# A change to a kernel

A Trainium2 kernel in raw Bass. Each change is traced through the code before it is run; then its result is given, and at the end why.

## The inputs

From the reference program:

~~~python
D_MODEL = 1024
BATCH = 1
SEQ = 1024
DEPTH = 2
DEC_BATCH = 8
DEC_SEQ = 4
PAST_LEN = 2048
PAGE_SIZE = 128
HEAD_DIM = 64
A_HEADS = 8
A_WIDTH = A_HEADS * HEAD_DIM
A_PATTERNS = ((128, 1), (512, 4), (2048, 16))
A_WIN_MAX = 2048
B_HEADS = 4
B_DK = 64
B_DV = 128
B_WIDTH = B_HEADS * B_DV
B_CHUNK = 128
ROPE_BASE = 10000.0
GN_EPS = 1e-5
C_HEADS = 16
C_KV_HEADS = 2
C_WIDTH = C_HEADS * HEAD_DIM
C_KV_WIDTH = C_KV_HEADS * HEAD_DIM
CMP_LEN = 32
CMP_STRIDE = 16
CMP_HIDDEN = 256
SEL_BLOCK = 64
SEL_TOPK = 16
SEL_FORCE = 1e9
C_WINDOW = 512
Q_BLOCK = 128
N_EVEN = (DEPTH + 1) // 2
N_ODD = DEPTH // 2
EVEN_SPLITS = (A_WIDTH, A_WIDTH, A_WIDTH, A_WIDTH, B_HEADS * B_DK, B_HEADS * B_DK, B_WIDTH, B_WIDTH)
D_IN_EVEN = 4 * A_WIDTH + 2 * B_HEADS * B_DK + 2 * B_WIDTH
D_MIX_EVEN = A_WIDTH + B_WIDTH
ODD_SPLITS = (C_WIDTH, C_KV_WIDTH, C_KV_WIDTH, C_KV_WIDTH, C_KV_WIDTH, C_KV_WIDTH, C_KV_WIDTH, 3 * C_HEADS, C_WIDTH)
D_MIX_ODD = C_WIDTH
RMS_EPS = 1e-6
~~~

The reference program's inputs, by name, type and shape:

~~~text
x_prompt: float32 [1, 1024, 1024]
x_sample: float32 [8, 4, 1024]
cache_a_k: float32 [1, 8, 2048, 8, 64]
cache_a_v: float32 [1, 8, 2048, 8, 64]
state_ret: float32 [1, 8, 4, 64, 128]
cache_c_kcmp: float32 [1, 160, 128, 2, 64]
cache_c_vcmp: float32 [1, 160, 128, 2, 64]
cache_c_ksel: float32 [1, 160, 128, 2, 64]
cache_c_vsel: float32 [1, 160, 128, 2, 64]
cache_c_kwin: float32 [1, 8, 512, 2, 64]
cache_c_vwin: float32 [1, 8, 512, 2, 64]
page_table: int32 [8, 16]
even_norm: float32 [1, 1024]
even_w_in: float32 [1, 1024, 3584]
even_w_out: float32 [1, 1024, 1024]
odd_norm: float32 [1, 1024]
odd_w_in: float32 [1, 1024, 2864]
odd_w_out: float32 [1, 1024, 1024]
cmp_pos_k: float32 [1, 32, 64]
cmp_w1_k: float32 [1, 2048, 256]
cmp_w2_k: float32 [1, 256, 64]
cmp_pos_v: float32 [1, 32, 64]
cmp_w1_v: float32 [1, 2048, 256]
cmp_w2_v: float32 [1, 256, 64]
final_norm: float32 [1024]
~~~

## The kernel

This version passes the check below. Parts that the changes do not touch are left out, as marked.

~~~python
import itertools
import concourse.bass as bass
from concourse import mybir
import numpy as np
import math
from contextlib import ExitStack
F32 = mybir.dt.float32
BF16 = mybir.dt.bfloat16
F32R = mybir.dt.float32r
I32 = mybir.dt.int32
ALU = mybir.AluOpType
ACT = mybir.ActivationFunctionType
AX = mybir.AxisListType.X
P = 128
D = 1024
T = 1024
NT = T // P
NB, NJ = 8, 4
NS = NB * NJ
ROWS = T + NS
HD = 64
# ... lines 22 to 29 left out
KD = D // P
CUT_AFTER = 5
BH, BDV = 4, 128
NPC = T // 16
NCB = NPC - 1
# ... lines 35 to 39 left out
def _constants():
# ... lines 41 to 45 left out
        at = sum(x.shape[1] for x in parts)
# ... lines 47 to 49 left out
        at = sum(x.shape[1] for x in parts)
# ... lines 51 to 63 left out
    t, c = np.arange(NT)[None, :, None], np.arange(NCB)[None, None, :]
# ... lines 65 to 97 left out
    new = np.arange(NS)[None, :]
    put("asbias", np.concatenate([np.concatenate([past, np.where(new // NJ == 4 * quad + sample, many(j - new % NJ), BIG)], axis=1)
# ... lines 100 to 131 left out
    for at, num in enumerate(nums):
# ... lines 133 to 163 left out
class FirstPair:
    def __init__(self, nc, ctx, constants, h, turned):
        def sem(nm):
            return ctx.semaphore(f"pair_{nm}")
        self.turned = turned
# ... lines 169 to 175 left out
        self.w1 = ctx.enter_context(nc.sbuf_tensor("cmp_w1_1", [P, 16, CH], F32))
# ... lines 177 to 182 left out
def project(nc, constants, src, w, n_cols, dst, gain, pair, holder):
# ... lines 184 to 200 left out
    def turned_place(t):
        block, half = divmod(t, 2)
        return pair.turned[block * P:(block + 1) * P, half * 512:(half + 1) * 512]
    with Phase(nc, holder) as ctx:
        def sb(nm, shape, dt=F32):
            return ctx.enter_context(nc.sbuf_tensor(f"{name}_{nm}", shape, dt))
        def sem(nm):
            return ctx.semaphore(f"{name}_{nm}")
# ... lines 209 to 222 left out
        loaded, squares, roots, inverses, rows_ready, turned, yT_written, y_high = (
            [sem(f"{n}{b}") for b in range(2)] for n in "loaded squares roots inverses rows_ready turned yT_written y_high".split())
# ... lines 225 to 237 left out
        with nc.Block() as block:
            @block.sync
            def _(sp):
# ... lines 241 to 254 left out
                def load_side(s):
                    q, k = divmod(s, KD)
# ... lines 257 to 407 left out
            def _(pe):
# ... lines 409 to 429 left out
                def products_turned(i, t):
                    b, u = out_buffer(i, t)
                    pe.wait_ge(evacuated[b], u)
                    block, half = divmod(t, 2)
# ... lines 434 to 441 left out
                def side_step(s):
                    q, k = divmod(s, KD)
# ... lines 444 to 466 left out
def project_out(nc, ident, src, w, dst, gates, residual, gain, following=None, norm_to=None, early=None, quad=None, first=None, holder=None):
# ... lines 468 to 476 left out
    comp = None
    if following is not None:
        w_next, next_cols, dst_next, turned_next, comp = following
# ... lines 480 to 489 left out
    if following is not None:
# ... lines 491 to 502 left out
    with Phase(nc, holder) as ctx:
        def sb(nm, shape, dt=F32):
            return ctx.enter_context(nc.sbuf_tensor(f"{name}_{nm}", shape, dt))
        def sem(nm):
            return ctx.semaphore(f"{name}_{nm}")
# ... lines 508 to 544 left out
        turned, y_high, yT_written = ([sem(f"{n}{b}") for b in range(2)] for n in "turned y_high yT_written".split())
# ... lines 546 to 580 left out
        def turn_of(t, second):
            r = t + (NT + 1 if second else 0)
            return r % 2, r // 2 - (0 if early is None else NT // 2)
        def split_of(t, second):
            r = t + (NT + 1 if second else 0)
# ... lines 586 to 589 left out
        def turned_place(p, t):
            what, i, c0, width = passes[p]
            block, half = divmod(t, 2)
# ... lines 593 to 617 left out
        with nc.Block() as block:
            @block.sync
            def _(sp):
# ... lines 621 to 644 left out
                def load_side(s):
                    q, k = divmod(s, KD)
# ... lines 647 to 683 left out
                def load_compressor(m):
# ... lines 685 to 698 left out
                    for g2 in range(2):
                        sp.dma_start(comp.w2k[:, :, g2, g2 * HD:(g2 + 1) * HD], comp.w2_of[0].rearrange("(c f) d -> f c d", f=P)).then_inc(w2_in, 16)
# ... lines 701 to 777 left out
            def _(act):
# ... lines 779 to 801 left out
                def evacuate(t, second):
                    b, u = turn_of(t, second)
# ... lines 804 to 893 left out
            def _(dve):
# ... lines 895 to 914 left out
                def y_low_part(t, second):
                    b, u = turn_of(t, second)
                    col = slice(t * P, (t + 1) * P)
                    dve.wait_ge(y_high[b], u + 1 if not second else NT // 2 + t // 2 + 1)
# ... lines 919 to 930 left out
                def sample_rows_turned(second):
                    b, u = turn_of(NT, second)
                    dve.wait_ge(turned[b], u + 1)
                    if second:
# ... lines 935 to 997 left out
                if comp is not None:
                    nc.vector.memset(ones[:, :], 1.0)
                    nc.vector.memset(comp.w2k[:, :, :, :], 0.0).then_inc(w2_zeroed, 1)
# ... lines 1001 to 1071 left out
            def _(pe):
                def turn(t, n, second):
                    b, u = turn_of(t, second)
# ... lines 1075 to 1077 left out
                    fr = z[:, t % 2, :] if second else x_of(t)
# ... lines 1079 to 1100 left out
                def products_turned(p, t):
                    b, u = out_buffer(p, t)
                    pe.wait_ge(evacuated[b], evacuations(number(p, t) - 3))
                    block, half = divmod(t, 2)
# ... lines 1105 to 1112 left out
                def side_step(s):
                    q, k = divmod(s, KD)
# ... lines 1115 to 1123 left out
                def y_ready(t, second):
                    b, u = split_of(t, second)
# ... lines 1126 to 1167 left out
class SparseLoads:
    def __init__(self, nc, ctx, constants, h, turned, mix_s, comp):
        def sb(nm, shape):
            return ctx.enter_context(nc.sbuf_tensor(nm, shape, F32))
        def sem(nm):
            return ctx.semaphore(f"sparse_{nm}")
        self.hp, self.turned, self.mix_s = h[0].rearrange("(t p) c -> p t c", p=P), turned, mix_s
        over_rows = sb("ss_pieces1", [P, 2, 16, HD])
        self.c_all = sb("ss_c_in", [P, 2, 16, P])
        self.c_in = [self.c_all[:, a, :, :] for a in range(2)]
        self.pieces = [sb("ss_pieces0", [P, 2, 16, HD]), over_rows]
        self.ks_in = sb("ss_ks_in", [P, 2, 16, P])
        self.o = sb("ss_o", [2 * 64, HD])
        self.o_stored = ctx.semaphore("ss_stored")
        self.gathered = {(n, a): ctx.semaphore(f"ss_gathered_{n}{a}") for n in ("c", "ks", "vs") for a in range(2)}
# ... lines 1183 to 1188 stand in the diff
    def store_pair(self, sp, p):
        for a in range(2):
            n = 2 * p + a
            for g in range(2):
                for j in range(NJ):
                    at = a * 64 + g * 32 + j * 8
                    sp.dma_start(self.mix_s[n * NJ + j, g * 512:(g + 1) * 512].rearrange("(r d) -> r d", d=HD),
                                 self.o[at:at + 8, :]).then_inc(self.o_stored, 16)
    def store_last_pair(self, sp):
        self.store_pair(sp, NB // 2 - 1)
    def load_keys(self, sp):
        for m, kcol in enumerate((KS, KW)):
            for g in range(2):
                for dup in range(2):
# ... lines 1203 to 1208 stand in the diff
class GatedRows:
    def gate(self, act, t):
        act.wait_ge(self.z_in[t], 16 * (len(self.gates) - 1))
        self.nc.scalar.activation(self.z[:, t, :], self.z[:, t, :], ACT.Silu).then_inc(self.gated[t], 1)
    def multiply(self, dve, t, right):
        dve.wait_ge(self.gated[t], 1)
        dve.wait_ge(self.x_in[t], 16)
        self.nc.vector.tensor_tensor(self.x[:, t, 0:512], self.x[:, t, 0:512], self.z[:, t, 0:512], ALU.mult)
        self.nc.vector.tensor_tensor(self.x[:, t, 512:D], right, self.z[:, t, 512:D], ALU.mult).then_inc(self.rows_ready[t], 1)
class OutLoads:
    def __init__(self, nc, ctx, comp, before, src, w, gates, order):
        def sem(nm):
            return ctx.semaphore(f"x2_{nm}")
        self.w, self.order, self.turned = w, order, before.turned
# ... lines 1223 to 1247 left out
    def load_gates(self, sp, g):
        i, half = divmod(g, 2)
# ... lines 1250 to 1253 left out
def attend_prompt(nc, constants, kind, h, mix, n_pairs, stores, kcmp=None, vcmp=None, next_loads=None, opening=None, out_loads=None, outer=None, holder=None):
# ... lines 1255 to 1271 left out
    for i in range(n_pairs):
        for half in range(2):
# ... lines 1274 to 1287 left out
            for c0 in range(0, len(slots), 4):
                pieces = []
                for x, (u, br, a, s0, blocks) in enumerate(slots[c0:c0 + 4]):
                    w = NCB if blocks is None else P
# ... lines 1292 to 1328 left out
    def end_of(segs, br):
        s0, blocks = next(x[1:3] for x in segs if x[0] == br)
        return s0 + (NCB if blocks is None else P * len(blocks))
# ... lines 1332 to 1385 left out
    def turned_after(what, x):
        return turned_of[what, x]
    with Phase(nc, holder) as ctx:
        def sb(name, shape, dt=F32):
            return ctx.enter_context(nc.sbuf_tensor(f"{kind}_{name}", shape, dt))
        def sem(name):
            return ctx.semaphore(f"{kind}_{name}")
        if sparse:
            con, con_in = opening.con, opening.con_in
        else:
            con, con_in = outer.pair.con, outer.pair.con_in
        qT = opening.qT if sparse else [outer.pair.qT, sb("qT1", [P, T])]
# ... lines 1398 to 1402 left out
        lsum = [sb(f"lsum{b}", [P, NC]) for b in range(UB)]
        coef_all = sb("coef", [P, N_COEF, NC])
        coef = [coef_all[:, b, :] for b in range(N_COEF)]
        if not sparse:
            oT = [outer.z[:, 0, b * 512:(b + 1) * 512] for b in range(2)]
            o_sb = [outer.z[:, 1, b * 512:(b + 1) * 512].rearrange("p (t c) -> p t c", t=4) for b in range(2)]
        if sparse:
# ... lines 1410 to 1416 stand in the diff
            v_loaded = outer.pair.v_loaded
            kT = [sb(f"kT{b}", [P, T]) for b in range(2)]
            v_sb = [outer.pair.v, sb("v1", [P, NT, P])]
        ring = [ctx.enter_context(nc.psum_tensor(f"{kind}_ps{b}", [P, 512], F32)) for b in range(RING)]
# ... lines 1421 to 1427 stand in the diff
        turned, bank_free = sem("turned"), [sem(f"bank_free{b}") for b in range(RING)]
        used, acc_taken = [sem("used0"), sem("used1")], sem("acc_taken")
        landing, out_done = (out_loads if sparse else outer).landing, sem("out_done")
        stored, rows_stored = landing.stored[0:-1], landing.stored[-1]
        last_group = len(units) // 4 - 1
        hp = h[0].rearrange("(t p) c -> p t c", p=P)
        def row_of(e, a, b, blocks):
            return pr[:, e, a:b] if blocks is not None else pr[:, 0, a + e * NCB:b + e * NCB]
# ... lines 1436 to 1466 left out
        def take(eng, what, x):
            eng.wait_ge(turned, turned_after(what, x))
# ... lines 1469 to 1482 left out
                by = coef_all[:, c0:c0 + 4, :].rearrange("p u e -> p (u e)").unsqueeze(2).broadcast_to([P, 8, HD])
                ins = nc.vector.tensor_tensor(to.rearrange("p (n d) -> p n d", d=HD), src.rearrange("p (n d) -> p n d", d=HD), by, ALU.mult)
                ins.then_inc(out_done if x == last_group else bank_free[entry_of[what, x] % RING], 1)
                return
            ins = nc.scalar.copy(to, src) if by_act(what, x) else nc.vector.tensor_copy(to, src)
            ins.then_inc(bank_free[entry_of[what, x] % RING], 1)
        with nc.Block() as block:
# ... lines 1490 to 1498 stand in the diff
                        sp.dma_start(vc_all[e * NCB:(e + 1) * NCB, e, :, :].rearrange("c g d -> c (g d)"), vcmp).then_inc(vc_loaded, 16)
                    opening.store_last_pair(sp)
                    out_loads.load_weights(sp)
                    for g in range(Z_RING):
                        out_loads.load_gates(sp, g)
                else:
                    outer.pair.landing.wait(sp)
# ... lines 1506 to 1513 left out
                for i in range(n_pairs) if sparse else []:
                    if i + 2 < n_pairs:
                        for e in range(2):
                            sp.wait_ge(scores[e], pair_first[i + 1])
                        opening.load_pair(sp, i + 2)
# ... lines 1519 to 1522 left out
                for g in range(len(units) // 4) if not sparse else []:
                    i = (g + 1) // 2
                    if (g == 0 or g % 2 == 1) and i + 2 < n_pairs:
                        sp.wait_ge(turned, turned_after("prep", ("k", i, 1)))
# ... lines 1527 to 1533 left out
                    if g % 2 == 0 and g // 2 + 2 < n_pairs:
                        for e in range(2):
                            sp.wait_ge(scores[e], pair_first[g // 2 + 1])
# ... lines 1537 to 1550 left out
                if sparse:
                    sp.wait_ge(opening.o_stored, 256 * (NB // 2))
            @block.tensor
            def _(pe):
# ... lines 1555 to 1574 left out
                def front_chunk(c):
# ... lines 1576 to 1586 left out
                    for x, (u, br, a, b, s0, blocks, o) in enumerate(pieces):
                        t = units[u][1]
                        for e in range(2):
                            half = slice(e * HD, (e + 1) * HD)
                            if blocks is None:
                                rhs = kc_all[half, g, a - s0:b - s0]
# ... lines 1593 to 1596 left out
                            if x == len(pieces) - 1:
                                ins.then_inc(scores[e], 1)
# ... lines 1599 to 1644 left out
                if sparse:
# ... lines 1646 to 1648 left out
                    pe.wait_ge(c_loaded, 64)
# ... lines 1650 to 1662 left out
            def _(act):
                def exp_unit(u):
                    for br, s0, blocks in units[u][3]:
                        w = NCB if blocks is None else P * len(blocks)
# ... lines 1667 to 1675 left out
                if sparse:
                    act.wait_ge(gate_loaded, 16)
# ... lines 1678 to 1688 left out
            def _(dve):
# ... lines 1690 to 1692 left out
                def mask_chunk(c):
                    for x, (u, br, a, b, s0, blocks, o) in enumerate(chunks[c][2]):
                        t, segs = units[u][1], units[u][3]
                        if follows[c, o] is not None:
                            dve.wait_ge(turned, turned_after("turn", (follows[c, o], 1)))
# ... lines 1698 to 1704 left out
                        for e in range(2):
                            if x == 0:
                                dve.wait_ge(scores[e], c + 1)
# ... lines 1708 to 1720 left out
                def take_acc(g):
                    for e in range(2):
                        dve.wait_ge(used[e], last_chunk[4 * g + 3] + 1)
                    if sparse:
                        i, half = divmod(g, 2)
                        dve.wait_ge(out_loads.z_in[g % Z_RING], 64 * (g // Z_RING + 1))
                        if i == 4 and half == 0:
                            dve.wait_ge(turned, turned_after("kv", (1, 1, 1)))
# ... lines 1729 to 1731 left out
                    if g >= 2:
                        dve.wait_ge(turned, turned_after("out", g - 2))
# ... lines 1734 to 1761 left out
            def _(pool):
                if sparse:
                    nc.gpsimd.memset(vc_all[:, :, :, :], 0.0).then_inc(zeroed, 1)
                    for s0 in fresh:
                        nc.gpsimd.memset(pr[:, 0, s0 + 2 * NCB:s0 + P], 0.0)
                for u, (i, t, at, segs) in enumerate(units if sparse else []):
# ... lines 1768 to 1770 left out
                    for br, s0, blocks in segs:
                        w = NCB if blocks is None else P * len(blocks)
# ... lines 1773 to 1787 left out
        def sem(nm):
            return ctx.semaphore(f"first_{nm}")
# ... lines 1790 to 1802 left out
        at = 0
# ... lines 1804 to 1813 left out
class EvenLoads:
    def __init__(self, nc, ctx, constants, h, cache_k, cache_v, trig, first):
        def sb(nm, shape):
            return ctx.enter_context(nc.sbuf_tensor(f"ev_{nm}", shape, F32))
        def sem(nm):
            return ctx.semaphore(f"ev_{nm}")
# ... lines 1820 to 1836 left out
        half = STR // 2
# ... lines 1838 to 1866 left out
def rest_of_even(nc, ctx, loads, quad, first, h, state_in, mix, trig, state_p, state_s):
# ... lines 1868 to 1888 left out
    for hh in range(BH):
# ... lines 1890 to 1893 left out
    def turned_after(*x):
        return entry_of[x] + 1
    def v_steps(q, u):
        return 4 * q + u + 1
    def sb(nm, shape, dt=F32):
        return ctx.enter_context(nc.sbuf_tensor(f"ev_{nm}", shape, dt))
    def sem(nm):
        return ctx.semaphore(f"ev_{nm}")
# ... lines 1902 to 1934 left out
    zeroed, q_zero, turned, bank_free = sem("zeroed"), sem("q_zero"), sem("turned"), [sem("bank_free0"), sem("bank_free1")]
    new_turned, new_taken = sem("new_turned"), sem("new_taken")
    scored, masked, probs, inverse, v_done, part_ready, d_ready = (
        sem(n) for n in "scored masked probs inverse v_done part_ready d_ready".split())
# ... lines 1939 to 1942 left out
        sem(n) for n in "r_turned r_copied a_raw a_ready o_raw u_raw o_copied stats st_new".split())
    d_step, var_ready, root_ready, coef_ready, normed, normed_dve, r_stored, c_stored = (
        sem(n) for n in "d_step var_ready root_ready coef_ready normed normed_dve r_stored c_stored".split())
    xs_in, sts_in, s_ready, sx_turned, sx_copied, q_masked, sa_raw, sa_ready, so_raw, so_copied = (
        sem(n) for n in "xs_in sts_in s_ready sx_turned sx_copied q_masked sa_raw sa_ready so_raw so_copied".split())
    svar_ready, sroot_ready, scoef_ready, s_normed, s_stored = (
        sem(n) for n in "svar_ready sroot_ready scoef_ready s_normed s_stored".split())
    def load_unit(sp, n):
        last_what, lq, lu = UNITS[n - N_RING]
        if last_what == "k":
            sp.wait_ge(turned, turned_after("k", 8 * lq + 2 * lu + 1, 3))
# ... lines 1954 to 1962 left out
    def take_k(eng, copy, s, a):
# ... lines 1964 to 1966 left out
        eng.wait_ge(turned, turned_after("k", s, a))
# ... lines 1968 to 1970 left out
    def take_p(eng, copy, q, n):
        nb, nu = bank("p", q, n)
        eng.wait_ge(turned, turned_after("p", q, n))
# ... lines 1974 to 1981 left out
    with nc.Block() as block:
# ... lines 1983 to 2020 left out
        def _(pool):
# ... lines 2022 to 2073 left out
            nc.gpsimd.memset(k_zero[:, :, :, :], 0.0).then_inc(zeroed, 1)
            pool.wait_ge(zeroed, 1)
# ... lines 2076 to 2084 left out
        def _(pe):
# ... lines 2086 to 2100 left out
            def turn_k(s, a):
                q, g = divmod(s, 8)
# ... lines 2103 to 2109 left out
            def scores(s):
                q, g = divmod(s, 8)
# ... lines 2112 to 2176 left out
            def chunk_out(i):
# ... lines 2178 to 2181 left out
                else:
                    pe.wait_ge(zeroed, 1)
# ... lines 2184 to 2229 left out
            for s in range(STEPS):
# ... lines 2231 to 2236 left out
                if s:
                    scores(s - 1)
# ... lines 2239 to 2251 left out
            scores(STEPS - 1)
# ... lines 2253 to 2272 left out
        def _(act):
            def chunk_copies(i):
# ... lines 2275 to 2277 left out
                else:
                    act.wait_ge(zeroed, 1)
# ... lines 2280 to 2341 left out
        def _(dve):
# ... lines 2343 to 2384 left out
            def mask_scores(q):
                dve.wait_ge(scored, 9 * (q + 1))
                if q:
                    dve.wait_ge(turned, turned_after("p", q - 1, 2))
# ... lines 2389 to 2411 left out
            def sample_states(hhs):
                for hh in hhs:
                    nb, nu = bank("state", hh)
                    dve.wait_ge(turned, turned_after("state", hh))
# ... lines 2416 to 2492 left out
class Compressor:
    def __init__(self, nc, ctx, con, first, w1, w2, pos, page_table, sub_of):
# ... lines 2495 to 2505 left out
        self.w1 = [ctx.enter_context(nc.sbuf_tensor("cmp_w1_0", [P, 16, CH], F32)), first.w1]
        self.w2k = ctx.enter_context(nc.sbuf_tensor("cmp_w2k", [P, 2, 2, P], F32))
# ... lines 2508 to 2555 left out
    def down_k(self, hid, blocks, out):
        for x, (c, g) in enumerate([(c, g) for c in range(2) for g in range(2)]):
            last = self.nc.tensor.matmul(out, self.w2k[:, c, g, :], hid[:, c, g, :], start=x == 0, stop=x == 3)
# ... lines 2559 to 2565 left out
def attend_samples_sparse(nc, constants, comp, following, h, kcmp, vcmp, pools, wins, gates, mix_s):
    PAIRS = NB // 2
    ITEMS = 2 * PAIRS
    NKEY = PAST + NJ
    HALVES = 2 * KD
# ... lines 2571 to 2575 left out
    N_STEPS = ITEMS * KD
    N_PC = 3
    SHARED = (0, 1, 2, 3, 4, 5)
    RING_W = 2
    turns_at, events_at = {}, {}
    def at(n, hh, what, *x):
        events_at.setdefault((n, hh), []).append((what, *x))
# ... lines 2583 to 2589 stand in the diff
        for a in range(2):
            turn_at(*slot(e, 5 + a), "win", p, a)
        for q in range(8):
            turn_at(*slot(e, 11 + q), "ks", p, q)
        turn_at(*slot(e, 15), "new", p, 0)
        n, c0 = ((1, 3), (2, 4), (4, 3), (5, 5))[p]
        at(n, c0, "cmp", p)
        at(n, c0 + 1, "norm", p)
# ... lines 2598 to 2613 stand in the diff
    for p in range(PAIRS):
        at(p + 1, 1, "down_k", p)
        at(PAIRS + p + 1, 1, "down_v", p)
        at(PAIRS + p + 1, 4, "cmp_values", p)
        at(PAIRS + p + 1, 4, "out", p)
    def slots():
        return itertools.product(range(ITEMS), range(HALVES))
    def last_slots():
        return [(ITEMS, hh) for hh in range(HALVES)]
# ... lines 2623 to 2630 left out
    def weights_turn(n, hh):
        at = [3 + 5 * l // 2 for l in range(KD)]
        x = (n - PAIRS + 1) * HALVES + hh
        return at.index(x) if x in at else None
# ... lines 2635 to 2641 left out
    for n, hh in [*slots(), *last_slots()]:
# ... lines 2643 to 2647 left out
    with Phase(nc) as ctx:
        def sb(nm, shape, dt=F32):
            return ctx.enter_context(nc.sbuf_tensor(f"ss_{nm}", shape, dt))
        def sem(nm):
            return ctx.semaphore(f"ss_{nm}")
# ... lines 2653 to 2656 left out
        split = [[x.rearrange("p s c -> p (s c)") for x in following.c_in],
                 [x[:, :, :, :].rearrange("p m s d -> p (m s d)") for x in following.pieces]]
        x_raw = [sb(f"x_raw{b}", [P, E_AT + 2 * XP]) for b in range(2)]
        sel_in = [following.ks_in[:, a, :, :] for a in range(2)]
        q_in = following.ks_in[0:NS, 1, 0:8, :].rearrange("p r (g d) -> p r g d", g=2)
# ... lines 2662 to 2669 left out
        pwin, pwinT = w_flat[1][:, 2304:2304 + 512 + NJ], w_flat[1][:, 2824:3336].rearrange("p (c k) -> p c k", c=4)
# ... lines 2671 to 2684 left out
        psel = sb("psel", [R2, NKEY])
        mins, nmax, lsum, coef = sb("mins", [R2, 8]), sb("nmax", [R2, 3]), sb("lsum", [R2, 3]), sb("coef", [R2, 3])
        o, o_cmp = following.o, sb("o_cmp", [R2, P])
# ... lines 2688 to 2699 left out
        hid_p = [hid[:, :, m, :, 0:NCB] for m in range(2)]
        kc_p, vc_p = pn[:, 0:NCB], o_cmp[0:NCB, :]
# ... lines 2702 to 2711 left out
        turned, bank_free = sem("turned"), [sem("bank_free0"), sem("bank_free1")]
# ... lines 2713 to 2717 left out
        win_max, win_probs, sel_masked, sel_max, sel_probs, inverse, coef_ready = (
            sem(n) for n in "win_max win_probs sel_masked sel_max sel_probs inverse coef_ready".split())
        dve_step, av_done, acc_taken, cmp_done, out_ready, stored = (
            sem("dve_step"), sem("av_done"), sem("acc_taken"), sem("cmp_done"), sem("out_ready"), following.o_stored)
        gathered = following.gathered
        def turned_after(what, p, x):
            return entry_of[what, p, x] + 1
# ... lines 2725 to 2741 left out
        def gather_quarter(pool, f, x):
            a, q = divmod(x, 4)
# ... lines 2744 to 2748 left out
            m, p = divmod(f, PAIRS)
# ... lines 2750 to 2753 left out
        def by_act(what, x):
            return what not in ("q", "new")
        def take(eng, what, p, x):
            nb, nu = bank(what, p, x)
            src = ps_t[nb]
            eng.wait_ge(turned, turned_after(what, p, x))
            copy = nc.scalar.copy if by_act(what, x) else nc.vector.tensor_copy
            if what == "ks":
                q, a = divmod(x, 2)
# ... lines 2763 to 2769 left out
            elif what == "new":
# ... lines 2771 to 2777 left out
            else:
                if p:
                    eng.wait_ge(av_done, p)
                if what == "psel":
                    last = copy(pselT[:, 4 * x:4 * x + 4, :], src[:, :].rearrange("p (c k) -> p c k", c=4))
                elif what == "pwin":
# ... lines 2784 to 2795 left out
        def turn_x(dve, t):
            f, l = divmod(t, KD)
# ... lines 2798 to 2812 left out
        def take_x_high(act, t):
            f, l = divmod(t, KD)
# ... lines 2815 to 2828 left out
        with nc.Block() as block:
            @block.sync
            def _(sp):
# ... lines 2832 to 2849 left out
                sp.dma_start(kcmp, kc_p).then_inc(p_stored, 16)
                sp.dma_start(vcmp, vc_p).then_inc(p_stored, 16)
                for p in range(1, PAIRS):
                    sp.wait_ge(turned, turned_after("win", p - 1, 1))
# ... lines 2854 to 2857 left out
                    if p == 3:
                        sp.wait_ge(out_ready, 1)
                        following.store_pair(sp, 0)
                    sp.wait_ge(av_done, p)
                    load_new(sp, p)
                    load_rows(sp, p, vw_in, wins[1], vw_loaded)
                sp.wait_ge(out_ready, 2)
                following.store_pair(sp, 1)
                sp.wait_ge(p_stored, 32)
                sp.wait_ge(x_turned, N_STEPS - KD)
                following.load_keys(sp)
# ... lines 2869 to 2874 stand in the diff
                for i in range(2):
                    following.load_pair(sp, i)
                following.load_values(sp)
            @block.gpsimd
            def _(pool):
                def next_sum(l):
                    pool.wait_ge(next_in[l % RING_W], 64 * (l // RING_W + 1))
# ... lines 2882 to 2886 left out
                pool.wait_ge(turned, turned_after("q", 0, 0))
                gather(pool, 0, 1, sel_in[1], 2, gathered["ks", 1])
                for n, hh in slots():
# ... lines 2890 to 2892 left out
                    if hh >= 7 and hh < 15 and n + 2 < ITEMS:
# ... lines 2894 to 2899 left out
                    for what, p, *x in events(n, hh):
# ... lines 2901 to 2904 left out
                        if what == "new":
                            pool.wait_ge(turned, turned_after("ks", p, 7))
# ... lines 2907 to 2909 left out
            def _(pe):
# ... lines 2911 to 2918 left out
                def turn(what, p, x):
                    to = start_of(what, p, x)
                    if what == "ks":
                        q, a = divmod(x, 2)
# ... lines 2923 to 2929 left out
                    elif what == "new":
# ... lines 2931 to 2938 left out
                    elif what == "psel":
                        pe.wait_ge(sel_probs, p + 1)
                        for c in range(4):
                            k0 = (4 * x + c) * P
                            last = nc.tensor.transpose(to[:, c * P:(c + 1) * P], psel[:, k0:k0 + P], con("ident"))
                    elif what == "pwin":
                        pe.wait_ge(win_probs, p + 1)
# ... lines 2946 to 2956 stand in the diff
                    def product(to, wh, wl, at, start=False, stop=False):
                        for i, (w, x) in enumerate(((wh, x_lo), (wl, x_hi), (wh, x_hi))):
                            last = nc.tensor.matmul(to, w, x[b][:, at:at + XP], start=start and i == 0, stop=stop and i == 2)
                        return last
                    def half(kind, c):
                        return w_hi[:, l, kind, c * P:(c + 1) * P], w_lo[:, l, kind, c * P:(c + 1) * P]
                    def both_halves(c):
                        return ws_hi[:, sum_at(l), c * P:(c + 1) * P], ws_lo[:, sum_at(l), c * P:(c + 1) * P]
                    if not second:
# ... lines 2966 to 2970 left out
                    if first and not second:
# ... lines 2972 to 2988 left out
                    if not shared(l):
                        even, odd = ps_h[second][:, 0:XP], ps_h[second][:, XP:2 * XP]
                        product(even, *half(0, second), 0)
                        product(even, *half(1, second), XO_AT)
                        product(odd, *half(0, second), XO_AT)
                        last = product(odd, *half(1, second), 1, stop=final)
                        if second:
# ... lines 2996 to 2999 left out
                    if not second:
# ... lines 3001 to 3009 left out
                def scores_new(p):
                    copied("new", p, 0)
# ... lines 3012 to 3022 left out
                def scores(p, x):
# ... lines 3024 to 3035 left out
                def down_k(p):
# ... lines 3037 to 3041 left out
                    for n, (c, g) in enumerate([(c, g) for c in range(2) for g in range(2)]):
                        last = nc.tensor.matmul(ps_m[:, M_KC], comp.w2k[:, c, g, :], hid[:, c, :, g, 0:NCS], start=n == 0, stop=n == 3)
# ... lines 3044 to 3065 left out
                def times_v(p):
                    for q in range(4):
                        copied("psel", p, q)
                    copied("pwin", p, 0)
                    copied("pnew", p, 0)
# ... lines 3071 to 3104 left out
                def other_work(n, hh):
                    for x in turns_of(n, hh):
                        turn(*x)
                    for what, p, *x in events(n, hh):
# ... lines 3109 to 3114 left out
                        if what == "new":
                            scores_new(p)
                        if what == "scores":
                            scores(p, *x)
# ... lines 3119 to 3133 left out
                for m in range(2):
                    pe.wait_ge(p_turned, KD * (m + 1))
                    for c in range(2):
                        comp.hidden(m, xT_p[m], NCB, ps_h[m], c).then_inc(p_hidden, 1)
# ... lines 3138 to 3143 left out
                comp.down_k(hid_p[0], NCB, ps_o[:, 0:NCB])
                comp.down_v(hid_p[1], NCB, ps_o[0:NCB, P:2 * P]).then_inc(p_products, 1)
# ... lines 3146 to 3156 left out
            def _(act):
# ... lines 3158 to 3179 left out
                def copy_scores(x):
                    act.wait_ge(s_ready, x + 1)
                    nc.scalar.copy(psel[:, x * 512:(x + 1) * 512], ps_s[:, :]).then_inc(s_free, 1)
                def other_work(n, hh):
                    if hh == 2 * SHARED[-1] + 1 and n < ITEMS:
                        take_both(n)
                    if hh == HALVES - 1 and n < ITEMS:
# ... lines 3187 to 3189 left out
                    if n < ITEMS and step_ahead(n, hh) is not None:
# ... lines 3191 to 3196 left out
                    for what, p, *x in events(n, hh):
                        if what == "down_v":
                            take_v(p)
                        if what == "scores" and p == 0 and x[0] < 4:
# ... lines 3201 to 3207 left out
                        if what == "mask":
                            act.wait_ge(win_max, p + 1)
                            nc.scalar.activation(pwin, pwin, ACT.Exp, scale=-1.0, bias=nmax[:, 2:3],
                                                 accum_out=lsum[:, 2:3]).then_inc(win_probs, 1)
                        if what == "exp":
                            act.wait_ge(sel_max, p + 1)
                            nc.scalar.activation(psel[:, :], psel[:, :], ACT.Exp, scale=-1.0, bias=nmax[:, 1:2],
                                                 accum_out=lsum[:, 1:2]).then_inc(sel_probs, 1)
                first, second = comp.w1[0][:, 0:KD, :], comp.w1[0][:, KD:2 * KD, :]
                nc.scalar.copy(w_hi[:, :, 0, :], first).then_inc(w_high, 1)
                nc.scalar.copy(w_hi[:, :, 1, :], second).then_inc(w_high, 1)
                act.wait_ge(w_summed, 1)
                nc.scalar.copy(ws_hi[:, :, :], w_sum).then_inc(w_high, 1)
                for m in range(2):
                    for c in range(2):
                        act.wait_ge(p_hidden, 2 * m + 2)
                        nc.scalar.activation(hid_p[m][:, c, :, :], ps_h[m][:, c * 256:c * 256 + 2 * NCB].rearrange("p (g b) -> p g b", g=2),
# ... lines 3225 to 3232 left out
            def _(dve):
# ... lines 3234 to 3281 left out
                    if shared(l):
                        last = nc.vector.tensor_tensor(ws_lo[:, sum_at(l), :], w_next[l % RING_W][:, 2, :], ws_hi[:, sum_at(l), :].bitcast(F32), ALU.subtract)
                    last.then_inc(next_cut, 1)
                def masked(x, fr):
                    chosen = bias.rearrange("p b s -> p (b s)").unsqueeze(1).broadcast_to([R2, 4, P])
                    to = psel[:, x * 512:(x + 1) * 512].rearrange("p (s k) -> p s k", s=4)
                    return nc.vector.tensor_tensor_reduce(out=to, in0=fr.rearrange("p (s k) -> p s k", s=4), in1=chosen, scale=1.0,
# ... lines 3289 to 3295 stand in the diff
                    nc.vector.tensor_tensor_reduce(out=pwin[:, 0:512], in0=ps_s[:, :], in1=con("winmask"), scale=1.0, scalar=3e38,
                                                   op0=ALU.add, op1=ALU.min, accum_out=mins[:, 6:7]).then_inc(s_free, 1)
                    dve.wait_ge(new_scored, p + 1)
                    for x, dst in enumerate((psel[:, PAST:NKEY], pwin[:, 512:512 + NJ])):
                        at = M_NEW.start + x * NJ
                        last = nc.vector.tensor_tensor_reduce(out=dst, in0=ps_m[:, at:at + NJ], in1=con("newmask"), scale=1.0,
                                                              scalar=3e38, op0=ALU.add, op1=ALU.min, accum_out=mins[:, 4 + x:5 + x])
# ... lines 3303 to 3325 left out
                    link(nc.vector.tensor_scalar(bias_b[:, :], score[:, :], -1e37, BIG, ALU.is_gt, ALU.mult))
                    link(nc.vector.tensor_copy(bias, bias_b[:, 0:32].unsqueeze(2).broadcast_to([R2, 32, 4])))
                def mask_first():
                    dve.wait_ge(s_free, 4)
                    for x in range(4):
                        last = masked(x, psel[:, x * 512:(x + 1) * 512])
                    last.then_inc(sel_masked, 1)
# ... lines 3333 to 3339 stand in the diff
                    if n < ITEMS and step_ahead(n, hh) is not None:
                        take_x_low(dve, step_ahead(n, hh))
                    for what, p, x in turns_of(n, hh):
                        if not by_act(what, x):
                            take(dve, what, p, x)
                    if weights_turn(n, hh) is not None:
                        next_low_part(weights_turn(n, hh))
                    for what, p, *x in events(n, hh):
# ... lines 3348 to 3357 left out
                        if what == "scores" and p and x[0] < 4:
                            mask_scores(p, *x)
                        if what == "scores" and x[0] == 4:
# ... lines 3361 to 3368 left out
                        if what == "coef":
                            dve.wait_ge(sel_probs, p + 1)
# ... lines 3371 to 3378 left out
                first, second = comp.w1[0][:, 0:KD, :], comp.w1[0][:, KD:2 * KD, :]
# ... lines 3380 to 3383 left out
                for kind, raw in enumerate((first, second)):
                    dve.wait_ge(w_high, kind + 1)
                    nc.vector.tensor_tensor(w_lo[:, :, kind, :], raw, w_hi[:, :, kind, :].bitcast(F32), ALU.subtract).then_inc(w_cut, 1)
                nc.vector.tensor_tensor(w_sum, first[:, SHARED[0]:SHARED[-1] + 1, :], second[:, SHARED[0]:SHARED[-1] + 1, :], ALU.add).then_inc(w_summed, 1)
# ... lines 3388 to 3390 left out
                dve.wait_ge(turned, turned_after("q", 0, 0))
# ... lines 3392 to 3403 left out
                nc.vector.tensor_copy(kc_p, ps_o[:, 0:NCB]).then_inc(p_ready, 1)
                nc.vector.tensor_copy(vc_p, ps_o[0:NCB, P:2 * P]).then_inc(p_ready, 1)
# ... lines 3406 to 3424 left out
def build(nc, i, o):
    h0 = nc.dram_tensor("h0", [ROWS, E_COLS], F32, kind="Internal").ap()
    h1 = nc.dram_tensor("h1", [ROWS, O_COLS], F32, kind="Internal").ap()
    h0_turned = nc.dram_tensor("h0_turned", [512, T], F32, kind="Internal").ap()
    mix0 = nc.dram_tensor("mix0", [ROWS, D], F32, kind="Internal").ap()
    mix1 = nc.dram_tensor("mix1", [ROWS, D], F32, kind="Internal").ap()
    h1_turned = nc.dram_tensor("h1_turned", [2 * D, T], F32, kind="Internal").ap()
    x1 = nc.dram_tensor("x1", [ROWS, D], F32, kind="Internal").ap()
    x2 = nc.dram_tensor("x2", [ROWS, D], F32, kind="Internal").ap()
    kcmp = nc.dram_tensor("kcmp", [P, NCB], F32, kind="Internal").ap()
    vcmp = nc.dram_tensor("vcmp", [NCB, P], F32, kind="Internal").ap()
# ... lines 3436 to 3438 left out
    with ExitStack() as ctx:
# ... lines 3440 to 3462 left out
        with Phase(nc, rounds) as inner:
            comp = Compressor(nc, inner, shared, ahead, (i["cmp_w1_k"], i["cmp_w1_v"]), (i["cmp_w2_k"], i["cmp_w2_v"]), (i["cmp_pos_k"], i["cmp_pos_v"]),
                              i["page_table"], i["const"][:, COLS["sub"][0]:COLS["sub"][1]])
            project_out(nc, ident, both(mix0), i["even_w_out"], both(x1), gates_e, x0,
                        i["odd_norm"], following=(i["odd_w_in"], O_COLS, both(h1), h1_turned, comp), quad=quad, first=ahead)
            gates_c = (both(h1), (ZC, ZC + D))
            opening = SparseLoads(nc, inner, con, both(h1), h1_turned, mix1[T:ROWS, :], comp)
            attend_samples_sparse(nc, con, comp, opening, both(h1), kcmp, vcmp, [i["pool_" + n] for n in ("kc", "vc", "ks", "vs")],
                                  (i["cache_c_kwin"], i["cache_c_vwin"]), gates, mix1[T:ROWS, :])
            early = OutLoads(nc, inner, comp, opening, both(mix1), i["odd_w_out"], gates_c, PROMPT_ORDER)
            attend_prompt(nc, con, "sparse", both(h1), mix1, 8, pairs, kcmp, vcmp, opening=opening, out_loads=early, holder=rounds)
# ... lines 3474 to 3487 left out
def kernel(**inputs):
# ... lines 3489 to 3497 left out
    for short, full in (("kc", "kcmp"), ("vc", "vcmp"), ("ks", "ksel"), ("vs", "vsel")):
# ... lines 3499 to 3507 left out
~~~

## The check

Each version is built for the chip and then run in the instruction-level simulator with its race detector on. The run must end, and the outputs must be finite and agree with the reference within bounds. A version can fail by a data race, a semaphore race, a deadlock, NaN or inf, wrong values, a read of memory that it has not written, or a refusal by the build. The simulator fills memory that was never written with NaN and refuses most reads of bytes that still belong to an earlier tile. The race detector takes semaphore waits and drains, with what follows from them, as order. Queue order serves between TensorE's matmuls and transposes, except in the row-tile case below; on another engine it does not order a compute instruction's write after an earlier compute instruction's read, whatever the distance. It also counts as data races, when nothing orders them, two engines on one PSUM bank and 32-partition quadrant, reads included; two matmuls from different row tiles of one tiling mode into one bank and quadrant; and two Pool instructions in which different Q7 cores both read or both write the same 16 partitions, the cores being counted from each operand's start partition. A wait on an engine's compute instruction covers its earlier compute instructions. Most reads of SBUF or PSUM bytes last written under another tensor's name are refused, padding included.

## Change 1, to the kernel above

~~~diff
--- before.py
+++ after.py
@@ -1183,6 +1183,8 @@
         self.k_in = [c[:, :, :].rearrange("p s c -> p (s c)").rearrange("p (t g a d) -> p t g a d", t=NT, g=2, a=2) for c in self.c_in]
         self.qT = [x[:, 0, :, :].rearrange("p s d -> p (s d)") for x in self.pieces]
         self.v_all = [x[:, 1, :, :].rearrange("p s d -> p (s d)").rearrange("p (t g d) -> p t g d", t=NT, g=2) for x in self.pieces]
+        self.kc_all = comp.w2k[:, :, :, :].rearrange("p c g k -> p (c g k)")[:, 0:2 * NCB].rearrange("p (g c) -> p g c", g=2)
+        self.c_loaded = sem("c_loaded")
         self.con = constants(ctx, "sparse", comp.w1[1][:, :, :].rearrange("p l f -> p (l f)"))
         self.con_in = sem("con_in")
         self.q_loaded, self.kv_loaded = ([sem(f"{n}{b}") for b in range(2)] for n in ("q_loaded", "kv_loaded"))
@@ -1203,6 +1205,10 @@
                     sp.dma_start(self.k_in[m][:, :, g, dup, :], self.hp[:, :, kcol + g * HD:kcol + (g + 1) * HD]).then_inc(self.kv_loaded[m], 16)
     def load_pair(self, sp, i):
         sp.dma_start(self.qT[i % 2], self.turned[i * P:(i + 1) * P, :]).then_inc(self.q_loaded[i % 2], 16)
+    def load_compressed(self, sp, kcmp):
+        for half in range(2):
+            for g in range(2):
+                sp.dma_start(self.kc_all[half * HD:(half + 1) * HD, g, :], kcmp[g * HD:(g + 1) * HD, :]).then_inc(self.c_loaded, 16)
     def load_values(self, sp):
         for m, vcol in enumerate((VS, VW)):
             sp.dma_start(self.v_all[m].rearrange("p t g d -> p t (g d)"), self.hp[:, :, vcol:vcol + P]).then_inc(self.kv_loaded[m], 16)
@@ -1410,7 +1416,7 @@
             k_in, v_all = opening.k_in, opening.v_all
             kT_all = out_loads.lent[:, :].rearrange("p (m g c) -> p m g c", m=2, g=2)
             gate = sb("gate", [P, NT, 16, 3])
-            kc_all = sb("kc_all", [P, 2, NCB])
+            kc_all, c_loaded = opening.kc_all, opening.c_loaded
             vc_all = sb("vc_all", [P, 2, 2, HD])
         else:
             k_in = [outer.pair.k_in, sb("k_in1", [P, NT, P])]
@@ -1421,7 +1427,7 @@
         ps_o = ctx.enter_context(nc.psum_tensor(f"{kind}_ps_o", [P, 512], F32))
         q_loaded = (opening if sparse else outer.pair).q_loaded
         kv_loaded = (opening if sparse else outer.pair).kv_loaded
-        c_loaded, gate_loaded, zeroed = sem("c_loaded"), sem("gate_loaded"), sem("zeroed")
+        gate_loaded, zeroed = sem("gate_loaded"), sem("zeroed")
         gate_open, gate_ready, vc_loaded = sem("gate_open"), sem("gate_ready"), sem("vc_loaded")
         scores = [sem(f"scores{e}") for e in range(2)]
         masked, probs, coef_ready, scaled = sem("masked"), sem("probs"), sem("coef_ready"), sem("scaled")
@@ -1490,9 +1496,6 @@
             @block.sync
             def _(sp):
                 if sparse:
-                    for half in range(2):
-                        for g in range(2):
-                            sp.dma_start(kc_all[half * HD:(half + 1) * HD, g, :], kcmp[g * HD:(g + 1) * HD, :]).then_inc(c_loaded, 16)
                     sp.dma_start(gate[:, :, :, :].rearrange("p t h x -> p t (h x)"), hp[:, :, GL:GL + 48]).then_inc(gate_loaded, 16)
                     sp.wait_ge(zeroed, 1)
                     for e in range(2):
@@ -2583,7 +2586,7 @@
     def turn_at(n, hh, what, p, x):
         turns_at.setdefault((n, hh), []).append((what, p, x))
     for p in range(PAIRS):
-        moved = max(0, p - 1) * 4
+        moved = (0, 0, 3, 7)[p]
         def slot(n, hh):
             return divmod(n * HALVES + hh - moved, HALVES)
         e, o = 2 * p, 2 * p + 1
@@ -2598,16 +2601,16 @@
         turn_at(n, c0 + 4, "pc", p, 0)
         at(n, c0 + 5, "share", p)
         at(n, c0 + 7, "sum", p)
-        at(*slot(o, 5 if p < 2 else 7), "new", p)
+        at(*slot(o, 5 if p < 2 else 6), "new", p)
         for x in range(5):
-            at(*slot(o, 3 + x if p == 0 else 2 * x - 1), "scores", p, x)
-        tail = 11 if p == 0 else 8
+            at(*slot(o, 3 + x if p == 0 else 2 * x - 2), "scores", p, x)
+        tail = 11 if p == 0 else 7
         at(*slot(o, tail), "mask", p)
         at(*slot(o, tail + 1), "exp", p)
-        turn_at(*slot(o, tail + 3), "pwin", p, 0)
+        turn_at(*slot(o, tail + 4), "pwin", p, 0)
+        turn_at(*slot(o, tail + 4), "pnew", p, 0)
         for x in range(4):
             turn_at(*slot(o, tail + 5 + x // 2), "psel", p, x)
-        turn_at(*slot(o, tail + 7), "pnew", p, 0)
         at(*slot(o, tail + 7), "coef", p)
         at(*slot(o, tail + 8), "values", p)
         at(*slot(o, tail + 9), "acc", p)
@@ -2869,6 +2872,7 @@
                 sp.wait_ge(out_ready, 3)
                 following.store_pair(sp, 2)
                 sp.wait_ge(cmp_scores, PAIRS)
+                following.load_compressed(sp, kcmp)
                 sp.wait_ge(s_ready, 5 * PAIRS)
                 following.con.load(sp, following.con_in)
                 sp.wait_ge(x_turned, N_STEPS)
@@ -2946,11 +2950,12 @@
                         for c in range(4):
                             last = nc.tensor.transpose(to[:, c * P:(c + 1) * P], pwin[:, c * P:(c + 1) * P], con("ident"))
                     else:
+                        pe.wait_ge(sel_probs, p + 1)
                         nc.tensor.transpose(to[0:NJ, 0:R2], psel[:, PAST:NKEY], con("ident"))
                         last = nc.tensor.transpose(to[0:NJ, R2:2 * R2], pwin[:, 512:512 + NJ], con("ident"))
                     last.then_inc(turned, 1)
                 def hidden(n, hh):
-                    l, second = divmod(hh, 2)
+                    l, second = divmod(hh, 2) if hh < HALVES - 4 else (KD - 2 + hh % 2, hh // 2 % 2)
                     t = n * KD + l
                     b = t % N_X
                     first, final = l == 0, l == KD - 1
@@ -3289,7 +3294,7 @@
                                                           scalar=3e38, op0=ALU.add, op1=ALU.min, accum_out=mins[:, x:x + 1])
                 def mask_scores(p, x):
                     dve.wait_ge(s_ready, 5 * p + x + 1)
-                    dve.wait_ge(turned, turned_after("pnew", p - 1, 0))
+                    dve.wait_ge(turned, turned_after("psel", p - 1, 3))
                     masked(x, ps_s[:, :]).then_inc(s_free, 1)
                 def window_scores(p):
                     dve.wait_ge(s_ready, 5 * p + 5)
@@ -3333,7 +3338,7 @@
                     dve.wait_ge(sel_masked, 1)
                     nc.vector.tensor_reduce(nmax[:, 1:2], mins[:, 0:5], AX, ALU.min).then_inc(sel_max, 1)
                 def other_work(n, hh):
-                    if hh == (HALVES - 2 if n == 1 else HALVES - 1) and n < ITEMS:
+                    if hh == HALVES - 2 and n < ITEMS:
                         add_parts(n, 0)
                     if hh == 0 and n:
                         add_parts(n - 1, 1)
~~~

### Trace

1. The hunks in order.
 - `SparseLoads.__init__`: adds `kc_all`, a view of `comp.w2k`, and semaphore `c_loaded`.
 - `load_compressed`: four DMAs kcmp -> `kc_all`, 16 each.
 - `attend_prompt`: takes `kc_all`, `c_loaded` from `opening`; drops its own tensor, semaphore and four DMAs.
 - Schedule: `moved` (0,0,4,8) -> (0,0,3,7); `new` 7 -> 6 for p >= 2; scores 2x-1 -> 2x-2 for p >= 1; tail 8 -> 7; `pwin` to tail+4; `pnew` to tail+4, before `psel`.
 - sync queue: calls `load_compressed` after `cmp_scores`.
 - `pnew` turn: adds a wait on `sel_probs`.
 - `hidden`: slots 12 to 15 of each item are re-ordered.
 - `mask_scores`: waits for `psel` 3 instead of `pnew`.
 - DVE: `add_parts(n, 0)` always at slot 14.

2. View. `w2k` is `[P, 2, 2, P]`, so 512 columns flat; NPC = 64, NCB = 63, and 0:126 becomes `[P, 2, 63]`. Each DMA moves a [64, 63] block of kcmp `[P, NCB]`; halves 0, 1 times g 0, 1 cover all 128 partitions and both g. Every element that `kc_all[half, g, a - s0:b - s0]` reads is therefore written, under the name `cmp_w2k`, by these DMAs. The older contents also carry that name, so the name rule is met.

3. Is `w2k` still wanted when the DMAs land? Its printed readers are `comp.down_k` (prompt, ahead of the loop) and `down_k(p)` at `at(p + 1, 1, ...)`, the last at slot (4,1). The DMAs follow `sp.wait_ge(cmp_scores, PAIRS)`; pair 3's `cmp` event is at (5,5). If its increment sits on the PE score matmul, as the name suggests, all four `down_k` calls precede it in PE order, and a wait on that instruction covers earlier ones. The line with the increment is left out. Whether `OutLoads` also borrows `w2k` lies in left-out lines; the printed ones do not show it.

4. Is kcmp in DRAM written by then? The same queue stores it with `then_inc(p_stored, 16)` and later runs `sp.wait_ge(p_stored, 32)`, ahead of `load_compressed`. The Trainium skill's DMA page says a dependent DMA must wait for the earlier one's full completion count; two stores give 32, so this is met.

5. Semaphore. 4 x 16 = 64 matches `pe.wait_ge(c_loaded, 64)`. The class names it `sparse_c_loaded`, which the sparse phase formerly used; that creation is removed, so there is no clash. In the even kind `c_loaded` is no longer defined, but the printed use is under `if sparse:`. The removed block had no wait of its own; the gate load after it needs none from it. SBUF falls by 504 bytes.

6. Schedule in global slots G = 16n + hh.
 - p=0: scores 19..23, mask 27, exp 28, pwin and pnew 31, psel 32, 32, 33, 33, coef 34, values 35, acc 36.
 - p=1: ks 43..50, scores 46, 48, 50, 52, 54, new 53, mask 55, exp 56, pwin/pnew 59, psel 60..61, values 63, acc 64.
 - p=2: base 61; win 66, 67; ks 72..79; new turn 76; scores 75, 77, 79, 81, 83; new 83; mask 84; pwin/pnew 88; psel 89..90; acc 93.
 - p=3: base 89; ks 100..107; scores 103..111; new 111; mask 112; pwin/pnew 116; psel 117..118; acc 121.
 For p = 2 and 3 scores, new and mask keep their old slots (76 + 2x - 1 = 77 + 2x - 2); only the e-side turns slip by one.

7. Do scores run before their keys are turned? ks x splits as (q, a), so score x wants turns 2x and 2x+1. For p=2, x=0 at 75 follows 72, 73; x=3 at 81 follows 78, 79. p=3: 103 follows 100, 101; 109 follows 106, 107. p=1: 46 follows 43, 44; 52 follows 49, 50. Every need lies in an earlier slot.

8. Is the selection bias ready? `sum` falls at 26, 43, 74, 92. Mask 27 (p=0) and first scores 46, 75, 103 come later; the next `sum` (43, 74, 92) comes after the last use of the former bias (27, 52, 81). At 83 and 111 `new` and scores 4 share a slot; `new` is appended first, and the window's `dve.wait_ge(new_scored, p + 1)` orders the read anyway. `out` at 84, 100, 116, 132 follows acc 36, 64, 93, 121.

9. `pnew` before `psel`. It reads `psel[:, PAST:NKEY]` and `pwin[:, 512:516]`. The first is closed by the added `pe.wait_ge(sel_probs, p + 1)`, the second by the preceding `pwin` turn's wait on `win_probs`. ACT's exp is at tail+1, three slots earlier, so PE's wait at tail+4 needs nothing later from ACT. Overwriting `psel` for the next pair now waits for `turned_after("psel", p - 1, 3)`, the last turn, which also covers `pwin` and `pnew` on the in-order PE. With the old `pnew` wait this would have raced; the hunk moves it. Times_v waits for all of the copies, in whatever order.

10. `hidden`, KD = 8: slots 12..15 give (6,0), (7,0), (6,1), (7,1). All (l, second) still occur once. SHARED ends at l=5, slot 11, so `take_both` at 11 is unaffected. The first bank ends at 13 (l=7 final), the second at 15; `add_parts(n, 0)` at 14 then reads `ps_h[0]` while PE writes `ps_h[1]`.

11. Does holding x of l=6 until slot 14 break its buffer? Step completions stay in order t=6 (14), t=7 (15), so a count per second half keeps its meaning. x of l=7 is now wanted at 13 instead of 14; its buffer's former user is at most t=5 when N_X >= 2, done at slot 11. `step_ahead`, N_X and the increment lines are left out; a per-half count or a turn of t=7 placed at slot 13 after `hidden` would break. Nothing printed shows either.

12. Weights of l=6 and 7 are replaced at x = 18 and 20, slots (4,2) and (4,4), after their last old use at (3,14) and (3,15), and before (4,12). The order holds.

13. Weighing: no printed line gives a fault. The riskiest new access is the DMA over `w2k`, closed by `sp.wait_ge(cmp_scores, PAIRS)`; the second is the slot 12 to 15 order, whose semaphore lines are unseen. The forecast is a pass, with a race or a hang from the x ring as the main doubt.

Verdict before the run: it passes the check (chance of passing: 75 in 100).

### Result

The version passed the check. It also gave the right result on a Trainium2 chip.

## Why change 1 passed

A near version failed with a data race:

~~~text
RaceCondition: Single-core race (core 0)
WRITE(ss_psel) without proper synchronization with prior op READ(ss_psel) which is PE instruction #5379, but this WRITE is only synchronized with PE instructions through #5326.
Prior Instruction I-10168 :  PE Matmult wait:S[ss_bank_free0]>=7 out=[dt.float32@ss_ps_t0_set:[[512, 4], [1, 128]]] in=[dt.float32@constants_shared_set:[[128, 128], [1, 128]], dt.float32@ss_psel_set+2048:[[2052, 128], [1, 4]]] start_tensor_calc=True stop_tensor_calc=True is_transpose=True tile_size=(128, 32) tile_position=(0, 0) 
[cut]
~~~

From that version to this one:

~~~diff
--- before.py
+++ after.py
@@ -2951,4 +2951,5 @@
                             last = nc.tensor.transpose(to[:, c * P:(c + 1) * P], pwin[:, c * P:(c + 1) * P], con("ident"))
                     else:
+                        pe.wait_ge(sel_probs, p + 1)
                         nc.tensor.transpose(to[0:NJ, 0:R2], psel[:, PAST:NKEY], con("ident"))
                         last = nc.tensor.transpose(to[0:NJ, R2:2 * R2], pwin[:, 512:512 + NJ], con("ident"))
~~~

The decisive place is the moved `pnew` turn. It now sits at `tail + 4`, ahead of the `psel` turns at `tail + 5` and `tail + 6`, and it transposes `psel[:, PAST:NKEY]`, which ACT rewrites in place by the `ACT.Exp` that increments `sel_probs`. In the kernel before the change `pnew` followed the `psel` turns, whose `pe.wait_ge(sel_probs, p + 1)` protected it on PE. In the new order only the `pwin` turn runs first, and it waits for `win_probs`, which says nothing of the selection exponential. The added `pe.wait_ge(sel_probs, p + 1)` restores the order.

The near version lacks just that line. Its message names a PE transpose, #5379, reading four columns at `ss_psel_set+2048`, the `PAST` part, and a write of `ss_psel` ordered with PE only through #5326. The writer is cut; likely it is that exponential.

The other side holds too: `mask_scores` now waits for `turned_after("psel", p - 1, 3)`, the later turn on PE, before DVE refills `psel`. The old `pnew` wait with the new order is not run.

The trace in hindsight. The forecast was right. Step 9 decided it: it named the read of `psel[:, PAST:NKEY]`, the added `sel_probs` wait that closes it, and the moved `mask_scores` wait; the near run bears out the first. Step 6 is false in "only the e-side turns slip by one": for pair 2 `pwin` goes from 87 to 88 and `pnew` from 91 to 88, for pair 3 from 115 to 116 and from 119 to 116. The other slot numbers recount correctly. Step 9 goes too far in "With the old `pnew` wait this would have raced": `mask_scores` first waits for `s_ready` at `5 * p + x + 1`. By its use that semaphore marks pair p's score matmuls, which follow pair p - 1's last `psel` turn in PE order (slots 46, 75, 103 after 33, 61, 90), so it would cover those reads already; the line that increments it is left out. Step 3 guessed where `cmp_scores` is incremented, and steps 3 and 11 rested on left-out lines for other borrowers of `w2k` and for the x ring; the pass settles both for this run.

To carry over. When a consumer's turn is moved ahead of another whose wait also protected it, check that it still stands behind a wait that covers the producer, and that the waits guarding the next overwrite cover whichever turn is now last.
